# A change to a kernel

A Trainium2 kernel in Tile. Each change is traced through the code before it is run; then its result is given, and at the end why.

## The inputs

From the reference program:

~~~python
D_MODEL = 1024
BATCH = 1
SEQ = 512
DEPTH = 2
GRID_W = 64
CTX_LEN = 256
N_MIXERS = 3
Q_BLOCK = 128
ROPE_THETA = 10000.0
NORM_EPS = 1e-6
N_MOD = 6
MLA_HEADS = 8
MLA_Q_LORA = 512
MLA_KV_LORA = 256
MLA_NOPE = 128
MLA_ROPE = 64
MLA_V = 128
CONV_WIDTH = 3
CONV_DIM = D_MODEL
GQA_HEADS = 16
GQA_KV_HEADS = 8
GQA_HEAD_DIM = 128
MOE_GROUPS = 4
MOE_EXPERTS_PER_GROUP = 8
MOE_EXPERTS = MOE_GROUPS * MOE_EXPERTS_PER_GROUP
MOE_TOP_K = 2
MOE_FF = 512
MOE_BLOCK = 128
kernel_name = "hybrid_mla_conv_gqa_hier_moe_dit"
~~~

The reference program's inputs, by name, type and shape:

~~~text
x: float32 [1, 512, 1024]
c: float32 [1, 1024]
ctx: float32 [1, 256, 1024]
c_ctx: float32 [1024]
w_mod: float32 [2, 1024, 6144]
b_mod: float32 [2, 6144]
norm_mix_g: float32 [2, 1024]
norm_ffn_g: float32 [2, 1024]
mla_w_dq: float32 [1, 1024, 512]
mla_g_q: float32 [1, 512]
mla_w_uq: float32 [1, 512, 1536]
mla_w_dkv: float32 [1, 1024, 320]
mla_g_kv: float32 [1, 256]
mla_w_ukv: float32 [1, 256, 2048]
mla_w_o: float32 [1, 1024, 1024]
conv_w_in: float32 [1, 1024, 3072]
conv_w: float32 [1, 3, 1024]
conv_w_out: float32 [1, 1024, 1024]
gqa_w_qkv: float32 [0, 1024, 4096]
gqa_q_norm_g: float32 [0, 128]
gqa_k_norm_g: float32 [0, 128]
gqa_w_o: float32 [0, 2048, 1024]
moe_w_group: float32 [2, 1024, 4]
moe_b_group: float32 [2, 4]
moe_w_expert: float32 [2, 1024, 32]
moe_b_expert: float32 [2, 32]
moe_w_gate: float32 [2, 32, 1024, 512]
moe_w_up: float32 [2, 32, 1024, 512]
moe_w_down: float32 [2, 32, 512, 1024]
final_norm_g: float32 [1024]
~~~

## The kernel

This version passes the check below. Parts that the changes do not touch are left out, as marked.

~~~python
from contextlib import ExitStack
import numpy as np
import concourse.bass as bass
import concourse.tile as tile
from concourse import mybir
from concourse._compat import with_exitstack
F32 = mybir.dt.float32
F32R = mybir.dt.float32r
BF16 = mybir.dt.bfloat16
I32 = mybir.dt.int32
AF = mybir.ActivationFunctionType
ALU = mybir.AluOpType
AX = mybir.AxisListType.X
PSUM = bass.MemoryType.PSUM
P = 128
D = 1024
SEQ = 512
CTX = 256
NKEY = CTX + SEQ
DEPTH = 2
GRID_W = 64
HEADS = 8
ROPE = 64
NOPE = 128
QL = 512
KVL = 256
EXPERTS = 32
GROUPS = 4
PER = 8
FF = 512
SLOTS = 64
# ... lines 32 to 34 left out
NTAB = 5
C_ID = 0
# ... lines 37 to 49 left out
def _constants():
# ... lines 51 to 67 left out
    for r in range(P):
        a, lo, i = (r % ROPE) // 32, (r % 32) < half, r % half
# ... lines 70 to 74 left out
def backbone(ctx: ExitStack, tc: tile.TileContext, A, out):
    nc = tc.nc
    sync, act, dve, pool, pe = nc.sync, nc.scalar, nc.vector, nc.gpsimd, nc.tensor
    keep = ctx.enter_context(tc.tile_pool(name="keep", bufs=1))
# ... lines 79 to 87 left out
    def split(hi, lo, src, lo_engine=dve):
# ... lines 89 to 112 left out
    ident = kc[:, C_ID:C_ID + P]
    iota = kc[:, C_IOTA:C_IOTA + SEQ]
    i8 = kc[:, C_I8:C_I8 + PER]
    ones = keep.tile([P, P], F32, name="ones")
    dve.memset(ones, 1.0)
    ones_b = keep.tile([P, P], BF16, name="ones_b")
    dve.memset(ones_b, 1.0)
    tri_b = keep.tile([P, P], BF16, name="tri_b")
    bcol = keep.tile([P, DEPTH, 6, 8], F32, name="bcol")
    gcol = keep.tile([P, 2, DEPTH, 8], F32, name="gcol")
    mcol = keep.tile([P, DEPTH, 6, 2, 8], F32, name="mcol")
    R = keep.tile([P, 4, EXPERTS, NTAB], BF16, name="R")
    posm = keep.tile([P, 4, EXPERTS], F32, name="posm")
    novi = keep.tile([1, EXPERTS], I32, name="novi")
    def mod_load(l, g, j):
        wt = wblk(f"wm{l}{g}{j}")
# ... lines 129 to 136 left out
        tps = psum.tile([P, 4, P], F32, tag="s1", name=f"mtp{l}{g}")
# ... lines 138 to 151 left out
    def mod_steps(psum, l, g):
# ... lines 153 to 155 left out
        def step(js):
            mps = psum.tile([P, 512], F32, tag="s1", name=f"mps{l}{g}{js[0]}")
            for j in js:
                mod_product(mps, mv[j], j, j == js[0], j == js[-1])
            m = mps.rearrange("k (p q) -> k p q", q=4)
            if js[0] == 0:
# ... lines 162 to 164 left out
            if js[-1] == 7:
                mod_finish(psum, l, g)
        return load, step
    def diag_rows(diag, col):
        dve.tensor_mul(diag.rearrange("k (p j) -> k p j", j=8),
                       ident.unsqueeze(2).to_broadcast([P, P, 8]),
                       col.unsqueeze(1).to_broadcast([P, P, 8]))
    def rstd_of(sp, ss, n, dim, name):
        v = sp.tile([P, n], F32, tag=f"rv{n}", bufs=2, name=name + "v")
        dve.tensor_scalar(v, ss, 1.0 / dim, EPS, op0=ALU.mult, op1=ALU.add)
        s = sp.tile([P, n], F32, tag=f"rs{n}", bufs=2, name=name + "s")
        act.activation(s, v, AF.Sqrt)
        r = sp.tile([P, n], F32, tag=f"rr{n}", bufs=4, name=name + "r")
        dve.reciprocal(r, s)
# ... lines 179 to 181 left out
        dve.tensor_scalar(t, t, -0.5, 1.5, op0=ALU.mult, op1=ALU.add)
        dve.tensor_mul(r, r, t)
        return r
    def sq_sum(dst, src, width, junk):
        act.activation(junk[:, :width], src, AF.Square, accum_out=dst)
    def transposed(tp, src):
        v = src.rearrange("t (p j) -> t j p", j=8)
        for j in range(8):
            pe.transpose(tp[:, j, :], v[:, j, :], ident)
    gates = {(l, e, i): None for l in range(DEPTH) for e in range(EXPERTS) for i in range(4)}
    downs = {}
    def load_gates(l, n, blk):
        e, h, w = n // 4, n % 4 // 2, ("moe_w_gate", "moe_w_up")[n % 2]
        if e < EXPERTS:
            b = blk(f"gu{l}_{n}", F32).rearrange("p (j f) -> p j f", j=4)
            sync.dma_start(b, A[w][l, e].rearrange("(p j) f -> p j f", j=8)[:, 4 * h:4 * h + 4, :])
            gates[l, e, n % 4] = b
    def load_down(l, e):
        if e < EXPERTS:
            downs[l, e] = []
            for h in range(2):
                b = wblk(f"d{l}_{e}_{h}").rearrange("p (q f) -> p q f", q=2)
                sync.dma_start(b, A["moe_w_down"][l, e][256 * h:256 * h + 256].rearrange("(q p) f -> p q f", q=2))
                downs[l, e].append(b)
    def wo_half(w, nm, dh, rawblk, blk):
        wv = w.rearrange("(k p) f -> p k f", p=P)
        raws, hi, lo, steps = [], [], [], []
        def load():
            for kh in range(2):
                raw = rawblk(f"wo{nm}{dh}{kh}")
                sync.dma_start(raw.rearrange("p (k f) -> p k f", k=4),
                               wv[:, 4 * kh:4 * kh + 4, dh * 512:(dh + 1) * 512])
                raws.append(raw)
        def make(kh, k):
            if k == 0:
                hi.append(blk(f"woh{nm}{dh}{kh}", F32R))
                lo.append(blk(f"wol{nm}{dh}{kh}", F32R))
            s = slice(k * 512, (k + 1) * 512)
            split(hi[kh][:, s], lo[kh][:, s], raws[kh][:, s], pool if k % 2 else dve)
        for kh in range(2):
# ... lines 222 to 228 stand in the diff
        gps = psum.tile([P, D], F32, tag="s2", name=f"g1ps{l}")
        for h in range(2):
            pe.matmul(gps[:, h * 512:(h + 1) * 512], ones, diag[:, h * 512:(h + 1) * 512], start=True, stop=True)
        act.copy(g1, gps)
        opt = big(f"opt{l}").rearrange("p (b f) -> p b f", b=4)
        n = 0
        for dh in range(2):
            wh, wl = halves[dh]
            for t in range(4):
                ps = psum.tile([P, 512], F32, tag="s1", name=f"op{l}{dh}{t}")
                for k in range(8):
# ... lines 240 to 245 stand in the diff
                xs = x[t][:, dh * 512:(dh + 1) * 512]
# ... lines 247 to 265 stand in the diff
            xn = hold["xn"][:, t % 2]
            ss = sp.tile([P, 1], F32, tag="ss1", bufs=4, name=f"fs{l}{t}")
# ... lines 268 to 291 stand in the diff
            def new(*shape):
                n = int(np.prod(shape))
                v = tb[:, at[0]:at[0] + n]
                at[0] += n
                if len(shape) == 2:
                    v = v.rearrange("p (a b) -> p a b", b=shape[1])
# ... lines 298 to 395 stand in the diff
            tA, tB = ozblk(f"mA{l}", F32), ozblk(f"mB{l}", F32)
            xTs = [tA[:, i * 1024:(i + 1) * 1024].rearrange("p (j s) -> p j s", j=8) for i in range(2)]
            yst = mp.tile([P, 2, 512], F32R, name=f"yst{l}")
            ohs = mp.tile([P, 512], F32R, name=f"ohs{l}")
            sl, hT = tB[:, :256], tB[:, 256:512]
            g2 = tB[:, 512:1024]
            xTo = tB[:, 1024:1536].rearrange("p (j s) -> p j s", s=SLOTS)
            ys = tB[:, 1536:2048]
            tab = mp.tile([P, EXPERTS + 1, 2], F32, name=f"tab{l}")
            tabh = mp.tile([P, EXPERTS, 2], F32, name=f"tabh{l}")
            sel = mp.tile([P, 2], F32, name=f"sel{l}")
            NB = 2
            def wgt(name, dt):
                return ozblk(name, dt) if int(name.split("_")[1]) % 11 > 8 else big(name, dt)
            def onehot(pos, first, nb, tag):
                pt = mp.tile([P, 4, nb, SLOTS], BF16, tag=f"pt{nb}", bufs=nb, name=f"pt{l}_{tag}")
                dve.tensor_tensor(pt, pos.unsqueeze(3).to_broadcast([P, 4, nb, SLOTS]),
                                  iota[:, first:first + SLOTS].unsqueeze(1).unsqueeze(1).to_broadcast([P, 4, nb, SLOTS]),
                                  op=ALU.is_equal)
                return pt
            def table(pt, r, nb, c0, tag):
                tb = psum.tile([P, nb, NTAB], F32, tag="xt", name=f"tb{l}_{tag}")
                for i in range(nb):
                    for t in range(4):
                        for h in range(2):
                            pe.matmul(tb[64 * h:64 * h + 64, i, :], pt[:, t, i, :], r[:, t, i, :],
                                      start=t == 0, stop=t == 3, tile_position=(0, 64 * h))
                cc = slice(c0, c0 + nb)
# ... lines 424 to 431 stand in the diff
                            pe.matmul(xt[:, j - js[0], :], part(t, w)[:, j, :], pt[:, t].rearrange("p i s -> p (i s)"),
                                      start=j == js[0] and t == 0 and w == 0, stop=j == js[-1] and t == 3 and w == 2)
                def out_():
                    for j in js:
                        act.activation(dst[:, j, :], xt[:, j - js[0], :], AF.Identity,
                                       bias=mcol[:, l, 3, 0, j:j + 1], scale=mcol[:, l, 4, 0, j:j + 1])
                if not evac:
                    return out_
                out_()
            def gate_up(xT, e, n, gu, between):
                c = FF * n // P
                for j in range(8):
                    for s in range(2):
                        w = gates[l, e, j // 4 * 2 + s]
                        for h in range(P // n):
                            pe.matmul(gu[n * h:n * h + n, s, :], xT[:, j, :n], w[:, j % 4, c * h:c * h + c],
                                      start=j == 0 and s == 0, stop=j == 7 and s == 1, tile_position=(0, n * h))
                    if j in between:
                        between[j]()
                act.activation(sl[:, :c], gu[:, 0, :], AF.Silu)
                dve.tensor_mul(sl[:, :c], sl[:, :c], gu[:, 1, :])
            def h_T(n, tag):
                c = FF * n // P
                tp = psum.tile([P, 256], F32, tag="ht", name=f"htp{l}_{tag}")[:, :c]
                for q in range(c // P):
                    pe.transpose(tp[:, q * P:(q + 1) * P], sl[:, q * P:(q + 1) * P], ident)
                act.copy(hT[:, :c], tp)
            def down(e, n, y):
                d = downs[l, e]
                for i in range(2):
                    for k in ((i, i + 2) if n == SLOTS else (i,)):
                        for h in range(2):
                            for u in (range(1) if n == SLOTS else range(2)):
                                at = 64 * h + n * u
                                s = k % 2 * P + k // 2 * 64 if n == SLOTS else n * (2 * u + k)
                                r = k // 2 if n == SLOTS else u
                                pe.matmul(y[at:at + n, :], hT[:, s:s + n], d[r][:, k % 2, 512 * h:512 * h + 512],
                                          start=k == 0, stop=k == (3 if n == SLOTS else 1), tile_position=(0, at))
            def weighted(y, tw, eng):
                dve.scalar_tensor_tensor(ys, y, tw[:, 1:2], g2, op0=ALU.mult, op1=ALU.mult)
                y0, y1 = yst[:, 0], yst[:, 1]
                act.copy(y0[:64], ys[:64])
                act.copy(y1[64:], ys[64:])
                dve.tensor_scalar(ohs, iota, tw[:, 0:1], None, op0=ALU.is_equal)
                eng.tensor_sub(y0[64:], ys[:64], y0[:64].bitcast(F32))
                eng.tensor_sub(y1[:64], ys[64:], y1[64:].bitcast(F32))
            def combine(ns, tag):
                for n in ns:
                    t, h = n // 2, n % 2
                    cps = psum.tile([P, 512], F32, tag="c", bufs=3, name=f"c{l}_{tag}_{n}")
# ... lines 482 to 484 left out
            def block(e, pos, first, tag):
                pt = onehot(pos, first, 1, tag)
                xr = psum.tile([P, 512], F32, tag="xt", name=f"xr{l}_{tag}")
                for t in range(4):
                    for w in range(3):
                        for h in range(2):
                            pe.matmul(xr[64 * h:64 * h + 64, :], pt[:, t, 0, :], part(t, w)[:, 4 * h:4 * h + 4, :],
                                      start=t == 0 and w == 0, stop=t == 3 and w == 2, tile_position=(0, 64 * h))
                act.copy(ys, xr)
                table(pt, R[:, :, e:e + 1, :], 1, EXPERTS, tag)
                tx = psum.tile([P, 4, 2, SLOTS], F32, tag="ht", name=f"tx{l}_{tag}")
                for j in range(4):
                    pe.transpose(tx[:, j], ys[:, j * P:(j + 1) * P], ident)
                for j in range(4):
                    for h in range(2):
                        k = 4 * h + j
                        act.activation(xTo[:, k, :], tx[:, j, h], AF.Identity,
                                       bias=mcol[:, l, 3, 0, k:k + 1], scale=mcol[:, l, 4, 0, k:k + 1])
                slo, hTo = ys[:, :256], ys[:, 256:]
                for q in range(2):
                    c = slice(q * P, (q + 1) * P)
                    gu = psum.tile([P, 2, P], F32, tag="o" if q == 0 else "c", bufs=1 if q == 0 else 3, name=f"gu{l}_{tag}{q}")
                    for j in range(8):
                        j = 4 * (j % 2) + j // 2
                        for s in range(2):
                            for h in range(2):
                                pe.matmul(gu[64 * h:64 * h + 64, s], xTo[:, j, :],
                                          gates[l, e, j // 4 * 2 + s][:, j % 4, 256 * h + q * P:256 * h + (q + 1) * P],
                                          start=j == 0 and s == 0, stop=j == 7 and s == 1, tile_position=(0, 64 * h))
                    act.activation(slo[:, c], gu[:, 0], AF.Silu)
                    dve.tensor_mul(slo[:, c], slo[:, c], gu[:, 1])
                y = psum.tile([P, 512], F32, tag="ht", name=f"y{l}_{tag}")
                dve.tensor_scalar(ohs, iota, tab[:, EXPERTS, 0:1], None, op0=ALU.is_equal)
                for q in range(2):
                    c = slice(q * P, (q + 1) * P)
                    tp = psum.tile([P, P], F32, tag="xt", name=f"htp{l}_{tag}{q}")
                    pe.transpose(tp, slo[:, c], ident)
                    act.copy(hTo[:, c], tp)
                    for k in (q, q + 2):
                        for h in range(2):
                            pe.matmul(y[64 * h:64 * h + 64, :], hTo[:, q * P + k // 2 * 64:q * P + k // 2 * 64 + 64],
                                      downs[l, e][k // 2][:, k % 2, 512 * h:512 * h + 512],
                                      start=k == 0, stop=k == 3, tile_position=(0, 64 * h))
                y0, y1 = yst[:, 0], yst[:, 1]
                cs = [slice(q * 256, (q + 1) * 256) for q in range(2)]
                for c in cs:
                    dve.scalar_tensor_tensor(ys[:, c], y[:, c], tab[:, EXPERTS, 1:2], g2[:, c], op0=ALU.mult, op1=ALU.mult)
                    act.copy(y0[:64, c], ys[:64, c])
                    act.copy(y1[64:, c], ys[64:, c])
                for c in cs:
                    dve.tensor_sub(y0[64:, c], ys[:64, c], y0[:64, c].bitcast(F32))
                    dve.tensor_sub(y1[:64, c], ys[64:, c], y1[64:, c].bitcast(F32))
                for q, c in enumerate(cs):
                    for t in range(4):
                        cps = psum.tile([P, 2, 256], F32, tag="c", bufs=3, name=f"c{l}_{tag}_{t}{q}")
# ... lines 540 to 543 left out
            def overflow(e, nv):
                with tc.If(nv > 1):
                    block(e, posm[:, :, e:e + 1], SLOTS, f"o{e}")
                    with tc.If(nv > 2):
                        block(e, posm[:, :, e:e + 1], 2 * SLOTS, f"p{e}")
                        with tc.If(nv > 3):
                            po = mp.tile([P, 4, 1], F32, tag="po", name=f"po{l}_{e}")
                            dve.tensor_scalar_add(po, posm[:, :, e:e + 1], -float(2 * SLOTS))
                            with tc.For_i(3, nv, 1):
                                dve.tensor_scalar_add(po, po, -float(SLOTS))
                                block(e, po, 0, f"q{e}")
            pts = {}
            def tables(b):
                es = slice(b * NB, (b + 1) * NB)
                pts[b] = onehot(posm[:, :, es], 0, NB, f"b{b}")
                def rest():
                    table(pts[b], R[:, :, es, :], NB, b * NB, f"b{b}")
                    for g in range(4):
                        dve.tensor_copy(tabh[32 * g:32 * g + 32, es], tab[64 * (g // 2):64 * (g // 2) + 32, es])
# ... lines 563 to 580 stand in the diff
                between, rest = {}, []
                if more:
                    between[1] = lambda: fetch(pts[b + 1], xTs[(b + 1) % 2], range(j0, j0 + 2), f"b{b + 1}n{n}")
                if e:
                    between[3] = lambda: combine(range(3), f"{e - 1}n{n}")
                    between[5] = lambda: combine(range(3, 6), f"{e - 1}n{n}")
                gu = psum.tile([P, 2, 256], F32, tag="gu", name=f"gu{l}_{e}_{n}")[:, :, :FF * n // P]
                gate_up(xTs[b % 2][:, :, SLOTS * i:SLOTS * i + SLOTS], e, n, gu, between)
                dve.tensor_copy(sel, (tab if n == SLOTS else tabh)[:, e])
                if more:
                    evac = fetch(pts[b + 1], xTs[(b + 1) % 2], range(j0 + 2, j0 + 4), f"b{b + 1}n{n}", False)
                h_T(n, f"{e}n{n}")
                if more:
                    evac()
# ... lines 595 to 597 left out
            for e in range(EXPERTS):
                b = e // NB
                nv = nc.values_load(novi[0:1, e:e + 1], min_val=0, max_val=SEQ // SLOTS)
                y = psum.tile([P, 512], F32, tag="y", name=f"y{l}_{e}")
                with tc.If(nv > 0) as many:
                    expert(e, SLOTS, y)
                    overflow(e, nv)
                with many.Else():
                    expert(e, SLOTS // 2, y)
                if e % 2 and b + 2 < EXPERTS // NB:
                    tables(b + 2)()
                weighted(y, sel, pool)
                if e == EXPERTS - 1:
                    combine(range(8), e)
                for n in range(4 * e + 11, 4 * e + 15):
                    load_gates(l, n, wgt)
                load_down(l, e + 3)
    QW = NOPE + ROPE
    KW = KVL + ROPE
    scale = float(QW ** -0.5)
    st_ps = ExitStack()
    psum_ = st_ps.enter_context(tc.tile_pool(name="ps0", bufs=1, space=PSUM))
    class _PS:
        def __init__(self, p, n2, n1):
            self.p, self.n = p, {"s2": n2, "s1": n1}
        def tile(self, shape, dt, tag, name):
            return self.p.tile(shape, dt, tag=tag, name=name, bufs=self.n[tag])
    ps0 = _PS(psum_, 2, 4)
# ... lines 626 to 629 left out
    with tc.tile_pool(name="start", bufs=1) as sp:
        x0 = load_x("xa")
        cx = sp.tile([P, 2, D], F32, name="cx")
        sync.dma_start(cx, A["ctx"][0].rearrange("(t p) d -> p t d", p=P))
# ... lines 634 to 636 left out
        for h in range(2):
            raw = wblk(f"wdq{h}")
            sync.dma_start(raw.rearrange("p (j f) -> p j f", j=4),
                           A["mla_w_dq"][0].rearrange("(p j) f -> p j f", j=8)[:, 4 * h:4 * h + 4, :])
            wdq.append(raw)
        sync.dma_start(ks, A["consts"][:, C_KEEP:C_START])
        sync.dma_start(kq, A["consts"][:, C_START:])
        gq = sp.tile([P, QL], F32, name="gq")
# ... lines 645 to 655 left out
        mps = ps0.tile([P, 512], F32, tag="s1", name="mps00")
        xsrc = x0 + [cx[:, 0], cx[:, 1]]
        xn = [sp.tile([P, D], F32, tag="xn", bufs=2, name=f"xn{i}") for i in range(6)]
        for g in ((0, 1), (2, 3), (4, 5)):
            ss = sp.tile([P, 2], F32, tag="ss2", bufs=2, name=f"xss{g[0]}")
# ... lines 661 to 663 left out
            for i in g:
                dve.tensor_scalar_mul(xn[i], xsrc[i], r[:, i % 2:i % 2 + 1])
                tp = ps0.tile([P, 8, P], F32, tag="s2", name=f"xtp{i}")
# ... lines 667 to 682 left out
        def modulated(hi, lo, raw, l, r, j, eng=dve):
            dve.tensor_scalar(raw, raw, mcol[:, l, 1, r, j:j + 1], mcol[:, l, 0, r, j:j + 1], op0=ALU.mult, op1=ALU.add)
            split(hi, lo, raw, eng)
        cq = [ps0.tile([P, 512], F32, tag="s1", name=f"cq{i}") for i in range(4)]
# ... lines 687 to 712 left out
        def cq_norms():
            ss = sp.tile([P, 4], F32, name="cqss")
# ... lines 715 to 720 left out
        def cq_T(t):
            tp = ps0.tile([P, 4, P], F32, tag="s1", name=f"cqtp{t}")
# ... lines 723 to 739 left out
        def ckv_norm(p, os):
            ss = sp.tile([P, 2], F32, tag="ss2", bufs=2, name=f"ckss{p}")
# ... lines 742 to 767 left out
        def ckv_T(t):
            tp = ps0.tile([P, 2, P], F32, tag="s1", name=f"cktp{t}")
# ... lines 770 to 774 left out
        for p in range(3):
            ps = ps0.tile([P, 2, 512], F32, tag="s2", name=f"ckv{p}")
# ... lines 777 to 794 left out
    with tc.tile_pool(name="att", bufs=1) as sp:
# ... lines 796 to 799 left out
        oT = [None] * 4
# ... lines 801 to 824 left out
        def q_nope(h):
            uH, uL, _ = parts[h // 2]
            ps = ps0.tile([P, SEQ], F32, tag="s1", name=f"q{h}")
# ... lines 828 to 831 left out
        def q_rope(hp):
            uH, uL, _ = parts[hp]
            ps = ps0.tile([P, SEQ], F32, tag="s1", name=f"qrp{hp}")
# ... lines 835 to 843 left out
            sw = ps0.tile([P, SEQ], F32, tag="s1", name=f"sw{hp}")
# ... lines 845 to 857 left out
        def values(hp, ts_):
# ... lines 859 to 862 left out
            for t in ts_:
                ps = ps0.tile([P, 2, P], F32, tag="s1", name=f"v{hp}_{t}")
# ... lines 865 to 874 left out
                kps = ps0.tile([P, 512], F32, tag="s1", name=f"k{h}{lo_}")[:, :hi_ - lo_]
# ... lines 876 to 880 left out
        prob, pT = {}, {}
# ... lines 882 to 907 left out
        def prob_T(u):
# ... lines 909 to 914 left out
            for k3 in range(2):
                tp = ps0.tile([P, 3, P], F32, tag="s1", name=f"ptp{u}{k3}")
# ... lines 917 to 924 left out
            av = ps0.tile([P, 256], F32, tag="s1", name=f"av{f}")
# ... lines 926 to 932 left out
        hold = {}
        def rope_a(hp):
            hold[hp] = q_rope(hp)
        def rope_b(hp):
            q_swap(hp, *hold[hp])
# ... lines 938 to 952 left out
        steps = {lg: mod_steps(ps0, *lg) for lg in ((0, 1), (0, 2), (1, 0), (1, 1), (1, 2))}
        before = []
        for u in range(32):
            now, todo = todo[:(2, 2, 1, 1, 2, 1, 1, 1)[u % 8]], todo[(2, 2, 1, 1, 2, 1, 1, 1)[u % 8]:]
            for lg in steps:
                js = [j for l, g, j in before if (l, g) == lg]
                if js:
                    side[u].append(lambda f=steps[lg][1], js=js: f(js))
# ... lines 961 to 971 left out
        for u in range(32 + 1):
# ... lines 973 to 983 left out
                split(*f)
            for f in side[u]:
                f()
            if u == 28:
                wo[0] = wo_half(A["mla_w_o"][0], 0, 0, wblk, wblk)
                wo[0][0]()
            if u >= 30:
                for f in wo[0][1][(u - 30) * 3:(u - 29) * 3]:
                    f()
        split(*attend(15))
    st_kv.close()
    bigp = ctx.enter_context(tc.tile_pool(name="big", bufs=12))
    def big(name, dt=F32):
        return bigp.tile([P, TILE * 4 // mybir.dt.size(dt)], dt, tag="blk", name=name)
# ... lines 998 to 1005 stand in the diff
                    f()
                if t == 3:
# ... lines 1008 to 1031 stand in the diff
            cw = sp.tile([P, 3, 8], F32, name="cw")
            with nc.allow_non_contiguous_dma(reason="3 x 1024 taps"):
                act.dma_start(cw, A["conv_w"][0].rearrange("w (m p) -> p w m", p=P))
            win = A["conv_w_in"][0].rearrange("(p j) f -> p j f", j=8)
            raws = {}
            def load_in(mq):
                for s in (1, 2, 0):
                    for h in range(2):
                        raw = wblk(f"wi{mq}{s}{h}")
                        sync.dma_start(raw.rearrange("p (j f) -> p j f", j=4),
                                       win[:, 4 * h:4 * h + 4, s * D + mq * 512:s * D + (mq + 1) * 512])
                        raws[mq, s, h] = raw.rearrange("p (j m c) -> p j m c", j=4, m=4)
            load_in(0)
            aH = [big(f"a1H{i}", F32R).rearrange("p (j t) -> p j t", j=4) for i in range(2)]
            aL = [big(f"a1L{i}", F32R).rearrange("p (j t) -> p j t", j=4) for i in range(2)]
            xT1 = [big(f"x1T{i}").rearrange("p (j t) -> p j t", j=4) for i in range(2)]
            xnb = [big(f"x1n{i}").rearrange("p (b f) -> p b f", b=2) for i in range(2)]
            for i in range(4):
                xn = xnb[i // 2][:, i % 2]
                ss = sp.tile([P, 1], F32, tag="ss1", bufs=4, name=f"yss{i}")
                sq_sum(ss, x1[i], D, xn)
                r = rstd_of(sp, ss, 1, D, f"yr{i}")
                dve.tensor_scalar_mul(xn, x1[i], r)
                tp = ps1.tile([P, 8, P], F32, tag="s2", name=f"ytp{i}")
                transposed(tp, xn)
                for h in range(2):
                    act.copy(xT1[h][:, :, i * P:(i + 1) * P], tp[:, 4 * h:4 * h + 4, :])
            ws_parts = {}
            def split_in(mm, s):
                w = big(f"wis{mm}{s}", F32R).rearrange("p (w j c) -> p w j c", w=2, j=8)
# ... lines 1062 to 1071 left out
            zT = [None] * 4
            wo1 = None
            for mm in range(8):
                if mm % 2 == 0:
                    zT[mm // 2] = ozblk(f"zT{mm // 2}").rearrange("p (w h t) -> p w h t", w=2, h=2)
                cps = {}
                for s in (1, 2, 0):
                    w = ws_parts[mm, s]
                    ps = ps1.tile([P, SEQ], F32, tag="s1", name=f"bcu{mm}{s}")
                    for j in range(8):
                        mm3(ps, w[:, 0, j], w[:, 1, j], aH[j // 4][:, j % 4, :], aL[j // 4][:, j % 4, :], j == 0, j == 7)
                    cps[s] = ps
# ... lines 1084 to 1087 left out
                if mm == 6:
                    wo1 = wo_half(A["conv_w_out"][0], 1, 0, wblk, wblk)
                    wo1[0]()
                if mm == 7:
                    for f in wo1[1]:
                        f()
                z = sp.tile([P, SEQ], F32, tag="z", name=f"z{mm}")
                act.copy(z, cps[1])
                cu = sp.tile([P, SEQ + 2], F32, tag="cu", name=f"cu{mm}")
                dve.memset(cu[:, 0:1], 0.0)
                dve.memset(cu[:, SEQ + 1:], 0.0)
                dve.tensor_mul(cu[:, 1:SEQ + 1], z, cps[2])
                dve.tensor_scalar_mul(z, cu[:, 0:SEQ], cw[:, 0, mm:mm + 1])
                dve.scalar_tensor_tensor(z, cu[:, 1:SEQ + 1], cw[:, 1, mm:mm + 1], z, op0=ALU.mult, op1=ALU.add)
                dve.scalar_tensor_tensor(z, cu[:, 2:SEQ + 2], cw[:, 2, mm:mm + 1], z, op0=ALU.mult, op1=ALU.add)
# ... lines 1103 to 1111 stand in the diff
        for t in range(4):
            if t % 2 == 0:
                ob = big(f"o{t}").rearrange("p (b f) -> p b f", b=2)
            o = ob[:, t % 2]
            ss = sp.tile([P, 1], F32, tag="ss1", bufs=4, name=f"oss{t}")
            sq_sum(ss, x1[t], D, o)
            r = rstd_of(sp, ss, 1, D, f"or{t}")
            dve.scalar_tensor_tensor(o, x1[t], r, fgr, op0=ALU.mult, op1=ALU.mult)
            sync.dma_start(out[0, t * P:(t + 1) * P, :], o)
_INS = ["x", "c", "ctx", "c_ctx", "w_mod", "b_mod", "norm_mix_g", "norm_ffn_g", "mla_w_dq", "mla_g_q", "mla_w_uq",
        "mla_w_dkv", "mla_g_kv", "mla_w_ukv", "mla_w_o", "conv_w_in", "conv_w", "conv_w_out", "moe_w_group",
        "moe_b_group", "moe_w_expert", "moe_b_expert", "moe_w_gate", "moe_w_up", "moe_w_down", "final_norm_g"]
_OUTS = [((1, SEQ, D), "float32")]
def kernel(**inputs):
    import concourse.bacc as _bacc
# ... lines 1127 to 1129 left out
    for name in _INS:
        a = np.ascontiguousarray(inputs[name])
        arrays[f"in_{name}_dram"] = a
        args[name] = nc.dram_tensor(f"in_{name}_dram", a.shape, mybir.dt.from_np(a.dtype), kind="ExternalInput").ap()
    k = _constants()
    arrays["consts_dram"] = k
    args["consts"] = nc.dram_tensor("consts_dram", k.shape, F32, kind="ExternalInput").ap()
# ... lines 1137 to 1143 left out
~~~

## The check

Each version is built for the chip and then run in the instruction-level simulator with its race detector on. The run must end, and the outputs must be finite and agree with the reference within bounds. A version can fail by a data race, a semaphore race, a deadlock, NaN or inf, wrong values, a read of memory that it has not written, or a refusal by the build. The simulator fills memory that was never written with NaN and refuses most reads of bytes that still belong to an earlier tile. Tile gives a tile its slot at its first write; tiles of one tag take their slots in the order in which the code first writes them, while other ready work may be reordered; a deadlock over slots is found when the kernel is built. The race detector takes semaphore waits and drains, with what follows from them, as order. Queue order serves between TensorE's matmuls and transposes, except in the row-tile case below; on another engine it does not order a compute instruction's write after an earlier compute instruction's read, whatever the distance. It also counts as data races, when nothing orders them, two engines on one PSUM bank and 32-partition quadrant, reads included; two matmuls from different row tiles of one tiling mode into one bank and quadrant; and two Pool instructions in which different Q7 cores both read or both write the same 16 partitions, the cores being counted from each operand's start partition. A wait on an engine's compute instruction covers its earlier compute instructions. Most reads of SBUF or PSUM bytes last written under another tensor's name are refused, padding included.

## Change 1, to the kernel above

~~~diff
--- before.py
+++ after.py
@@ -222,7 +222,7 @@
             for k in range(4):
                 steps.append(lambda kh=kh, k=k: make(kh, k))
         return load, steps, hi, lo
-    def out_projection(psum, sp, l, hi, lo, halves, x, big, per_tile):
+    def out_projection(psum, sp, l, hi, lo, halves, x, big, within, per_tile):
         g1b = big(f"g1{l}")
         g1, diag = g1b[:, :D], g1b[:, D:]
         diag_rows(diag, mcol[:, l, 2, 0, :])
@@ -240,6 +240,8 @@
                     s = slice(k % 4 * 512, (k % 4 + 1) * 512)
                     mm3(ps, hi(k)[:, t * P:(t + 1) * P], lo(k)[:, t * P:(t + 1) * P],
                         wh[k // 4][:, s], wl[k // 4][:, s], k == 0, k == 7)
+                    if k == 6:
+                        within(dh, t)
                 tmp = opt[:, n % 4]
                 n += 1
                 dve.tensor_mul(tmp, ps, g1[:, dh * 512:(dh + 1) * 512])
@@ -247,19 +249,20 @@
                 dve.tensor_add(xs, xs, tmp)
                 per_tile(dh, t)
     def router_parts(psum, sp, l, x, big):
-        wr = sp.tile([P, 8, GROUPS + EXPERTS], F32, tag="wr", name=f"wr{l}")
+        NL = GROUPS + EXPERTS
+        wr = sp.tile([P, 8, NL], F32, tag="wr", name=f"wr{l}")
         act.dma_start(wr[:, :, :GROUPS], A["moe_w_group"][l].rearrange("(p j) f -> p j f", j=8))
         act.dma_start(wr[:, :, GROUPS:], A["moe_w_expert"][l].rearrange("(p j) f -> p j f", j=8))
-        bg = sp.tile([P, GROUPS], F32, tag="bg", name=f"bg{l}")
-        act.dma_start(bg, A["moe_b_group"][l].partition_broadcast(P))
-        be = sp.tile([P, EXPERTS], F32, tag="be", name=f"be{l}")
-        act.dma_start(be, A["moe_b_expert"][l].partition_broadcast(P))
-        lg = sp.tile([P, 4, GROUPS + EXPERTS], F32, tag="lg", name=f"lg{l}")
+        bias = sp.tile([P, NL], F32, tag="bge", name=f"bge{l}")
+        act.dma_start(bias[:, :GROUPS], A["moe_b_group"][l].partition_broadcast(P))
+        act.dma_start(bias[:, GROUPS:], A["moe_b_expert"][l].partition_broadcast(P))
+        lg = sp.tile([P, 4, NL], F32, tag="lg", name=f"lg{l}")
+        one_ = sp.tile([P, 1], F32, tag="one", name=f"one{l}")
         hold = {}
         fparts = [big(f"fp{l}{i}", BF16).rearrange("p (w f) -> p w f", w=4) for i in range(3)]
         def part(t, w):
             return (fparts[t][:, w] if t < 3 else fparts[w][:, 3]).rearrange("k (j p) -> k j p", j=8)
-        def one(t):
+        def norm(t):
             if t == 0:
                 hold["xn"] = big(f"xn{l}").rearrange("p (b f) -> p b f", b=2)
                 hold["fT"] = big(f"fT{l}").rearrange("p (b j t) -> p b j t", b=2, j=8)
@@ -268,24 +271,38 @@
             sq_sum(ss, x[t], D, xn)
             r = rstd_of(sp, ss, 1, D, f"fr{l}{t}")
             dve.tensor_scalar_mul(xn, x[t], r)
+            if t == 3:
+                act.activation(one_, ss, AF.Exp, scale=0.0)
         def parts_of(t):
             v = hold["xn"][:, t % 2].rearrange("k (p j) -> k j p", j=8)
+            eng = pool if t == 3 else dve
             for w in range(3):
-                act.copy(part(t, w), v)
+                if t == 3 and w == 0:
+                    act.copy(part(t, w), v)
+                else:
+                    eng.tensor_copy(part(t, w), v)
                 if w < 2:
-                    dve.tensor_sub(v, v, part(t, w))
-        def two(t):
+                    eng.tensor_sub(v, v, part(t, w))
+        def turn(t):
             xn, fT = hold["xn"][:, t % 2], hold["fT"][:, t % 2]
             tp = psum.tile([P, 8, P], F32, tag="s2", name=f"ftp{l}{t}")
             transposed(tp, xn)
             for j in range(8):
-                act.activation(fT[:, j], tp[:, j, :], AF.Identity,
-                               bias=mcol[:, l, 3, 0, j:j + 1], scale=mcol[:, l, 4, 0, j:j + 1])
-            ps = psum.tile([P, GROUPS + EXPERTS], F32, tag="s1", name=f"lgp{l}{t}")
+                m, b = mcol[:, l, 4, 0, j:j + 1], mcol[:, l, 3, 0, j:j + 1]
+                if j < 4:
+                    act.activation(fT[:, j], tp[:, j, :], AF.Identity, bias=b, scale=m)
+                else:
+                    dve.tensor_scalar(fT[:, j], tp[:, j, :], m, b, op0=ALU.mult, op1=ALU.add)
+        def logits(t):
+            fT = hold["fT"][:, t % 2]
+            ps = psum.tile([P, P], F32, tag="s1", name=f"lgp{l}{t}")
             for j in range(8):
-                pe.matmul(ps, fT[:, j, :], wr[:, j, :], start=j == 0, stop=j == 7)
-            act.copy(lg[:, t, :], ps)
-            parts_of(t)
+                pe.matmul(ps[:NL], wr[:, j, :], fT[:, j, :], start=j == 0, stop=j == 7)
+            lT = sp.tile([P, P], F32, tag="lT", name=f"lT{l}{t}")
+            act.copy(lT[:NL], ps[:NL])
+            pt = psum.tile([P, NL], F32, tag="s1", name=f"lgt{l}{t}")
+            pe.transpose(pt, lT[:NL], ident[:NL, :NL])
+            act.copy(lg[:, t, :], pt)
         def route():
             tb = big(f"rtmp{l}")
             at = [0]
@@ -298,98 +315,102 @@
                 elif len(shape) == 3:
                     v = v.rearrange("p (a b c) -> p a b c", b=shape[1], c=shape[2])
                 return v
-            def softmax(src, w):
-                m, e, s = new(4), new(4, w), new(4)
-                dve.tensor_reduce(m, src, axis=AX, op=ALU.max)
-                dve.tensor_sub(e, src, m.unsqueeze(2).to_broadcast([P, 4, w]))
-                act.activation(e, e, AF.Exp)
-                dve.tensor_reduce(s, e, axis=AX, op=ALU.add)
-                dve.reciprocal(s, s)
-                dve.tensor_mul(e, e, s.unsqueeze(2).to_broadcast([P, 4, w]))
-                return e
-            def first_max(v, w):
-                m, q, k, o = new(4), new(4, w), new(4), new(4, w)
-                dve.tensor_reduce(m, v, axis=AX, op=ALU.max)
-                dve.tensor_tensor(q, v, m.unsqueeze(2).to_broadcast([P, 4, w]), op=ALU.is_lt)
-                iw = i8[:, :w].unsqueeze(1).to_broadcast([P, 4, w])
-                dve.scalar_tensor_tensor(q, q, 100.0, iw, op0=ALU.mult, op1=ALU.add)
-                dve.tensor_reduce(k, q, axis=AX, op=ALU.min)
-                dve.tensor_tensor(o, iw, k.unsqueeze(2).to_broadcast([P, 4, w]), op=ALU.is_equal)
-                return o
-            def dot(a, b, w):
-                t, s = new(4, w), new(4)
-                dve.tensor_mul(t, a, b)
-                dve.tensor_reduce(s, t, axis=AX, op=ALU.add)
-                return s
-            gp = softmax(lg[:, :, :GROUPS], GROUPS)
-            gb = new(4, GROUPS)
-            dve.tensor_add(gb, gp, bg.unsqueeze(1).to_broadcast([P, 4, GROUPS]))
-            gh = first_max(gb, GROUPS)
-            gw = dot(gp, gh, GROUPS)
-            sel, eb = new(4, PER), new(4, PER)
-            big4 = new(4, PER, GROUPS)
-            ghb = gh.unsqueeze(2).to_broadcast([P, 4, PER, GROUPS])
-            dve.tensor_mul(big4, lg[:, :, GROUPS:].rearrange("p t (g e) -> p t e g", g=GROUPS), ghb)
-            dve.tensor_reduce(sel, big4, axis=AX, op=ALU.add)
-            big5 = new(4, PER, GROUPS)
-            dve.tensor_mul(big5, be.rearrange("p (g e) -> p e g", g=GROUPS).unsqueeze(1)
-                           .to_broadcast([P, 4, PER, GROUPS]), ghb)
-            dve.tensor_reduce(eb, big5, axis=AX, op=ALU.add)
-            ep = softmax(sel, PER)
-            dve.tensor_add(eb, eb, ep)
-            o1 = first_max(eb, PER)
-            dve.scalar_tensor_tensor(eb, o1, -1e30, eb, op0=ALU.mult, op1=ALU.add)
-            o2 = first_max(eb, PER)
-            oo = new(4, PER)
-            dve.tensor_add(oo, o1, o2)
-            asg, W = new(4, EXPERTS), new(4, EXPERTS)
-            ghe = gh.unsqueeze(3).to_broadcast([P, 4, GROUPS, PER])
-            def spread(dst, src):
-                dve.tensor_mul(dst.rearrange("p t (g e) -> p t g e", g=GROUPS), ghe,
-                               src.unsqueeze(2).to_broadcast([P, 4, GROUPS, PER]))
-            spread(asg, oo)
-            asg_b = sp.tile([P, 4, EXPERTS], BF16, tag="asgb", name=f"asgb{l}")
-            dve.tensor_copy(asg_b, asg)
+            def wide(v, w):
+                return v.unsqueeze(2).to_broadcast([P, v.shape[1], w])
+            def groups_of(v):
+                return v[:, :, :GROUPS]
+            def experts_of(v):
+                return v[:, :, GROUPS:].rearrange("p t (g e) -> p t g e", g=GROUPS)
+            def both(f, *vs):
+                f(0, GROUPS, *[groups_of(v) for v in vs])
+                f(1, PER, *[experts_of(v) for v in vs])
+            m = [new(4), new(4, GROUPS)]
+            rs = new(4 + 4 * GROUPS)
+            rsum = [rs[:, :4], rs[:, 4:].rearrange("p (t g) -> p t g", g=GROUPS)]
+            prob, sc = new(4, NL), new(4, NL)
+            def bc(i, v, w):
+                return (v.unsqueeze(2).to_broadcast([P, 4, w]) if i == 0
+                        else v.unsqueeze(3).to_broadcast([P, 4, GROUPS, w]))
+            both(lambda i, w, a: dve.tensor_reduce(m[i], a, axis=AX, op=ALU.max), lg)
+            both(lambda i, w, p, a: dve.tensor_sub(p, a, bc(i, m[i], w)), prob, lg)
+            act.activation(prob, prob, AF.Exp)
+            both(lambda i, w, p: dve.tensor_reduce(rsum[i], p, axis=AX, op=ALU.add), prob)
+            dve.reciprocal(rs, rs)
+            both(lambda i, w, p: dve.tensor_mul(p, p, bc(i, rsum[i], w)), prob)
+            dve.tensor_add(sc, prob, bias.unsqueeze(1).to_broadcast([P, 4, NL]))
+            gp, gs = groups_of(prob), groups_of(sc)
+            gq, gh, gk = new(4, GROUPS), new(4, GROUPS), new(4)
+            ep = prob[:, :, GROUPS:]
+            q, o = new(4, GROUPS, PER), [new(4, GROUPS, PER), new(4, GROUPS, PER)]
+            es, k = experts_of(sc), m[1]
+            ie = i8.unsqueeze(1).unsqueeze(1).to_broadcast([P, 4, GROUPS, PER])
+            ig = i8[:, :GROUPS].unsqueeze(1).to_broadcast([P, 4, GROUPS])
+            dve.tensor_reduce(m[0], gs, axis=AX, op=ALU.max)
+            dve.tensor_reduce(m[1], es, axis=AX, op=ALU.max)
+            dve.tensor_tensor(gq, gs, bc(0, m[0], GROUPS), op=ALU.is_lt)
+            dve.tensor_tensor(q, es, bc(1, m[1], PER), op=ALU.is_lt)
+            dve.scalar_tensor_tensor(gq, gq, 100.0, ig, op0=ALU.mult, op1=ALU.add)
+            dve.scalar_tensor_tensor(q, q, 100.0, ie, op0=ALU.mult, op1=ALU.add)
+            dve.tensor_reduce(gk, gq, axis=AX, op=ALU.min)
+            dve.tensor_reduce(k, q, axis=AX, op=ALU.min)
+            dve.tensor_tensor(gh, ig, bc(0, gk, GROUPS), op=ALU.is_equal)
+            dve.tensor_tensor(o[0], ie, bc(1, k, PER), op=ALU.is_equal)
+            dve.scalar_tensor_tensor(es, o[0], -1e30, es, op0=ALU.mult, op1=ALU.add)
+            dve.tensor_mul(gq, gp, gh)
+            dve.tensor_reduce(m[1], es, axis=AX, op=ALU.max)
+            dve.tensor_tensor(q, es, bc(1, m[1], PER), op=ALU.is_lt)
+            dve.scalar_tensor_tensor(q, q, 100.0, ie, op0=ALU.mult, op1=ALU.add)
+            dve.tensor_reduce(k, q, axis=AX, op=ALU.min)
+            dve.tensor_tensor(o[1], ie, bc(1, k, PER), op=ALU.is_equal)
+            dve.tensor_add(q, o[0], o[1])
+            asg = sp.tile([P, 4, EXPERTS], BF16, tag="asg", name=f"asg{l}")
+            dve.tensor_mul(asg.rearrange("p t (g e) -> p t g e", g=GROUPS), q, bc(1, gh, PER))
             pp = psum.tile([P, 4, EXPERTS], F32, tag="s1", name=f"pp{l}")
             for t in range(4):
                 for u in range(t + 1):
-                    pe.matmul(pp[:, t, :], tri_b if u == t else ones_b, asg_b[:, u, :], start=u == 0, stop=u == t)
+                    pe.matmul(pp[:, t, :], tri_b if u == t else ones_b, asg[:, u, :], start=u == 0, stop=u == t)
             cp = psum.tile([1, EXPERTS], F32, tag="s1", name=f"cp{l}")
             for u in range(4):
-                pe.matmul(cp, ones_b[:, :1], asg_b[:, u, :], start=u == 0, stop=u == 3)
-            w1, w2 = dot(ep, o1, PER), dot(ep, o2, PER)
-            wsum = new(4)
-            dve.tensor_add(wsum, w1, w2)
-            dve.reciprocal(wsum, wsum)
-            wt, t2 = new(4, PER), new(4, PER)
-            for w, o, dst in ((w1, o1, wt), (w2, o2, t2)):
-                dve.tensor_mul(w, w, wsum)
-                dve.tensor_mul(w, w, gw)
-                dve.tensor_mul(dst, o, w.unsqueeze(2).to_broadcast([P, 4, PER]))
-            dve.tensor_add(wt, wt, t2)
-            spread(W, wt)
-            left = W
-            for q in range(3):
-                dve.tensor_copy(R[:, :, :, 2 + q], left)
-                if q < 2:
-                    nxt = new(4, EXPERTS)
-                    dve.tensor_sub(nxt, left, R[:, :, :, 2 + q])
-                    left = nxt
+                pe.matmul(cp, ones_b[:, :1], asg[:, u, :], start=u == 0, stop=u == 3)
+            dve.tensor_reduce(gk, gq, axis=AX, op=ALU.add)
+            w = [new(4, GROUPS), new(4, GROUPS)]
+            p4 = ep.rearrange("p t (g e) -> p t g e", g=GROUPS)
+            for i in range(2):
+                dve.tensor_mul(q, p4, o[i])
+                dve.tensor_reduce(w[i], q, axis=AX, op=ALU.add)
             p1 = new(4, EXPERTS)
             dve.scalar_tensor_tensor(p1, pp, 1.0, asg, op0=ALU.add, op1=ALU.mult)
             dve.tensor_scalar_add(posm, p1, -1.0)
-            cmp = new(EXPERTS, PER)[:1]
             cs = new(EXPERTS)[:1]
-            dve.tensor_copy(cs, cp)
-            th = new(PER)[:1]
-            dve.tensor_scalar(th, i8[:1, :], float(SLOTS), 0.0, op0=ALU.mult, op1=ALU.add)
-            dve.tensor_scalar(th[:, :1], th[:, :1], 0.0, float(SLOTS // 2), op0=ALU.mult, op1=ALU.add)
-            dve.tensor_tensor(cmp, cs.unsqueeze(2).to_broadcast([1, EXPERTS, PER]),
-                              th.unsqueeze(1).to_broadcast([1, EXPERTS, PER]), op=ALU.is_gt)
-            dve.tensor_reduce(cs, cmp, axis=AX, op=ALU.add)
-            dve.tensor_copy(novi, cs)
-        return one, two, route, part
-    def moe(l, x, big, part):
+            act.copy(cs, cp)
+            def rest():
+                ws_ = new(4, GROUPS)
+                dve.tensor_add(ws_, w[0], w[1])
+                dve.reciprocal(ws_, ws_)
+                dve.tensor_mul(ws_, ws_, gh)
+                W = q
+                for i in range(2):
+                    dve.tensor_mul(w[i], w[i], ws_)
+                    dve.tensor_mul(w[i], w[i], wide(gk, GROUPS))
+                    dve.tensor_mul(o[i], o[i], bc(1, w[i], PER))
+                dve.tensor_add(W, o[0], o[1])
+                left = W.rearrange("p t g e -> p t (g e)")
+                for n in range(3):
+                    dve.tensor_copy(R[:, :, :, 2 + n], left)
+                    if n < 2:
+                        dve.tensor_sub(left, left, R[:, :, :, 2 + n])
+                cmp = new(EXPERTS, PER)[:1]
+                th = new(PER)[:1]
+                dve.tensor_scalar(th, i8[:1, :], float(SLOTS), 0.0, op0=ALU.mult, op1=ALU.add)
+                dve.tensor_scalar(th[:, :1], th[:, :1], 0.0, float(SLOTS // 2), op0=ALU.mult, op1=ALU.add)
+                dve.tensor_tensor(cmp, cs.unsqueeze(2).to_broadcast([1, EXPERTS, PER]),
+                                  th.unsqueeze(1).to_broadcast([1, EXPERTS, PER]), op=ALU.is_gt)
+                dve.tensor_reduce(cs, cmp, axis=AX, op=ALU.add)
+                dve.tensor_copy(novi, cs)
+                act.activation(cs, cs, AF.Silu)
+            return rest
+        return norm, parts_of, turn, logits, route, part
+    def moe(l, x, big, part, weights):
         with ExitStack() as st:
             psum = st.enter_context(tc.tile_pool(name=f"mps{l}", bufs=1, space=PSUM))
             mp = st.enter_context(tc.tile_pool(name=f"mp{l}", bufs=1))
@@ -424,8 +445,8 @@
                 dve.tensor_reduce(tab[:, cc, 0], tb[:, :, 0:2], axis=AX, op=ALU.add)
                 dve.tensor_scalar_add(tab[:, cc, 0], tab[:, cc, 0], 4096.0)
                 dve.tensor_reduce(tab[:, cc, 1], tb[:, :, 2:5], axis=AX, op=ALU.add)
-            def fetch(pt, dst, js, tag, evac=True):
-                xt = psum.tile([P, len(js), NB * SLOTS], F32, tag="xt", name=f"xt{l}_{tag}_{js[0]}")
+            def fetch(pt, dst, js, tag, evac=True, bank="xt"):
+                xt = psum.tile([P, len(js), NB * SLOTS], F32, tag=bank, name=f"xt{l}_{tag}_{js[0]}")
                 for j in js:
                     for t in range(4):
                         for w in range(3):
@@ -563,18 +584,21 @@
                 return rest
             rest = tables(0)
             for h in range(2):
-                fetch(pts[0], xTs[0], range(4 * h, 4 * h + 4), "b0")
+                fetch(pts[0], xTs[0], range(4 * h, 4 * h + 4), "b0", bank="xt" if h else "o")
+            weights()
             rest()
+            tables(1)()
+            for n in (8, 9, 10):
+                load_gates(l, n, wgt)
             diag = big(f"g2d{l}")[:, :D]
             diag_rows(diag, mcol[:, l, 5, 0, :])
             gps = psum.tile([P, 512], F32, tag="c", bufs=3, name=f"g2ps{l}")
-            for h in range(2):
-                pe.matmul(gps[64 * h:64 * h + 64, :], ones[:, :64], diag[:, h * 512:(h + 1) * 512],
-                          start=True, stop=True, tile_position=(0, 64 * h))
-            act.copy(g2, gps)
-            tables(1)()
-            for n in (8, 9, 10):
-                load_gates(l, n, wgt)
+            def start():
+                for h in range(2):
+                    pe.matmul(gps[64 * h:64 * h + 64, :], ones[:, :64], diag[:, h * 512:(h + 1) * 512],
+                              start=True, stop=True, tile_position=(0, 64 * h))
+                act.copy(g2, gps)
+            start()
             def expert(e, n, y):
                 b, i = e // NB, e % NB
                 more, j0 = b + 1 < EXPERTS // NB, 4 * i
@@ -998,8 +1022,14 @@
     def finish_mixer(psum, sp, l, hi, lo, w, first_half, x):
         load1, steps1, h1, l1 = wo_half(w, l, 1, wblk, big)
         load1()
-        one, two, route, part = router_parts(psum, sp, l, x, big)
+        norm, parts_of, turn, logits, route, part = router_parts(psum, sp, l, x, big)
         work = list(steps1)
+        def within(dh, t):
+            if dh == 1:
+                if t:
+                    turn(t - 1)
+                if t > 1:
+                    logits(t - 2)
         def per_tile(dh, t):
             if dh == 0:
                 for f in work[2 * t:2 * t + 2]:
@@ -1008,24 +1038,26 @@
                     load_down(l, 0)
                     load_down(l, 1)
             else:
-                one(t)
+                norm(t)
                 if t:
-                    two(t - 1)
-        out_projection(psum, sp, l, hi, lo, ((first_half[2], first_half[3]), (h1, l1)), x, big, per_tile)
+                    parts_of(t - 1)
+        out_projection(psum, sp, l, hi, lo, ((first_half[2], first_half[3]), (h1, l1)), x, big, within, per_tile)
         load_down(l, 2)
         for n in range(6):
             load_gates(l, n, big)
-        two(3)
+        turn(3)
+        logits(2)
+        logits(3)
+        parts_of(3)
         for n in range(6, 8):
             load_gates(l, n, big)
-        route()
-        return part
+        return part, route()
     x1 = load_x("xb")
     with tc.tile_pool(name="sm0", bufs=1) as sp:
-        part = finish_mixer(ps0, sp, 0, lambda k: oT[k // 2][:, 0, k % 2, :], lambda k: oT[k // 2][:, 1, k % 2, :],
+        part, rest = finish_mixer(ps0, sp, 0, lambda k: oT[k // 2][:, 0, k % 2, :], lambda k: oT[k // 2][:, 1, k % 2, :],
                      A["mla_w_o"][0], wo[0], x1)
     st_ps.close()
-    moe(0, x1, big, part)
+    moe(0, x1, big, part, rest)
     with tc.tile_pool(name="ps1", bufs=1, space=PSUM) as psum_:
         ps1 = _PS(psum_, 2, 4)
         with tc.tile_pool(name="sm1", bufs=1) as sp:
@@ -1103,9 +1135,9 @@
                 dve.tensor_mul(z, z, cps[0])
                 split(zT[mm // 2][:, 0, mm % 2, :], zT[mm // 2][:, 1, mm % 2, :], z)
         with tc.tile_pool(name="sm1b", bufs=1) as sp:
-            part = finish_mixer(ps1, sp, 1, lambda k: zT[k // 2][:, 0, k % 2, :], lambda k: zT[k // 2][:, 1, k % 2, :],
+            part, rest = finish_mixer(ps1, sp, 1, lambda k: zT[k // 2][:, 0, k % 2, :], lambda k: zT[k // 2][:, 1, k % 2, :],
                          A["conv_w_out"][0], wo1, x1)
-    moe(1, x1, big, part)
+    moe(1, x1, big, part, rest)
     with tc.tile_pool(name="fin", bufs=1) as sp:
         fgr = big("fgr")[:, :D]
         act.dma_start(fgr, A["final_norm_g"].partition_broadcast(P))
~~~

### Trace

1. Hunks in order.
 - `out_projection`: new callback `within(dh, t)` at k == 6, inside an open accumulation in an `s1` bank.
 - `router_parts`: one `bias` tile replaces `bg`/`be`; new `one_` [P,1]; `one`/`two` become `norm`, `turn`, `logits`, `parts_of`; logits are computed transposed through `lT` and a PE transpose.
 - `route`: all four groups are routed at once in `rtmp` (a `big` tile), and a closure `rest` is returned that writes `R` and `novi`.
 - `fetch`: new `bank` argument; the first batch uses tag `o` and then `xt`.
 - `moe` start: `weights()` runs after the fetches; `tables(1)()` and `load_gates` 8, 9, 10 now come before `diag = big(f"g2d{l}")` and `diag_rows`; the g2 matmuls move into `start()`.
 - `finish_mixer` and callers: new order; `part, route()` returned; `rest` passed to `moe`.

2. `within` first. For dh 1 it runs turn(0) at t=1; turn(1), logits(0) at t=2; turn(2), logits(1) at t=3. Then turn(3), logits(2), logits(3), parts_of(3). Does `xn[t%2]` get overwritten early? norm(2) in per_tile(1,2) follows turn(0) and parts_of(0), both issued by per_tile(1,1). norm(3) follows parts_of(1) of per_tile(1,2). `fT` slot 0 is rewritten by turn(2) at t=3, after logits(0) at t=2; slot 1 by turn(3), after logits(1). The semaphores for these come from Tile. Each turn also precedes the in-place subtraction in its own parts_of, so the transposes see the normalised rows.

3. Are the logits operands legal? `pe.matmul(ps[:NL], wr[:, j, :], fT[:, j, :])` gives 36 x 128. `act.copy(lT[:NL], ps[:NL])` writes exactly the 36 rows that the transpose reads. `ident[:NL, :NL]` is 36 x 36, and the output is [128, 36]. Each is under one 2 KiB bank. The `s1` tag has 4 slots: the open `op`, `lgp` and `lgt` make three. The `turn` evacuations are shared between ACT and DVE on one tile's banks, which Tile's bank tracking serialises. The pool subtractions in parts_of(3) touch SBUF only, as the Trainium skill's PSUM page demands of GpSimd.

4. Does `rtmp` overflow? Float counts: m 4+16, rs 20, prob and sc 144 each, gq/gh/gk 36, q and o 384, w 32, p1 128, cs 32, making 940; `rest` adds 16+256+8, making 1220. The tile has at least 2048 floats, since `tA[:, i * 1024:(i + 1) * 1024]` takes two such pieces from a block of this kind and `g1b` takes two of D=1024.

5. Values in `route`. Each group's first and second maxima are formed, then `asg` masks with `gh`. In `rest`, `ws_ = 1/(w0+w1)` is masked by `gh`, and each `w[i]` is multiplied by it and by `gk`, the chosen group's probability. That is the old formula with the group mask applied later. `gk` is reused as the group weight only after `gh` has been formed from it. `k = m[1]` is overwritten by a reduce after its old value was consumed by `q`.

6. Does `rest` read anything of a closed pool? It reads w, gh, gk, o, q, cs (all in `rtmp`, pool `big`), `i8` and `R`. `asg`, in the closed `sm` pool, is last read by `p1` before that. The table of block 0 is computed by moe's own `rest()`, after `weights()`. `novi` is loaded in the expert loop, after it too.

7. `fetch` with bank `o`: [128, 4, 128] fp32 is 2 KiB, one bank. Printed moe tags are xt, ht, gu, y, o and c with 3: eight banks, as before.

8. Now the `blk` slots: `bigp = ...(name="big", bufs=12)`, one tag. First writes in code order in finish_mixer: g1, opt, four woh/wol, xn, fT, fp0, fp1, fp2, which is 11; then gates 0 to 5. g1, opt and the four wo blocks go free when the projection ends, so after gates 0-5 there are 11 live: xn, fT, three fp, six gates. Gates 6 and 7 come after parts_of(3), so xn and fT can go free. That leaves fp0-2 plus gates 0-7, 11 tiles. `rtmp` is the twelfth.

9. `rtmp` lives into `moe` until `weights()`. Between `rtmp` and `weights()` no `big` tile is first written: tA and tB are `ozblk`, and the tables use `mp`. So `rtmp` itself goes free after `rest`.

10. Next are `load_gates(l, n, wgt)` for 8, 9, 10. `int(name.split("_")[1]) % 11 > 8` is 8, 9, 10 > 8: gate 8 goes to `big`, gates 9 and 10 to `ozblk`. Gate 8 takes the slot that `rtmp` left. Live: fp0-2, gates 0-8, exactly 12.

11. Then `diag_rows(diag, ...)` first writes `g2d`, the thirteenth. Who can give it a slot? fp0-2 are read by every later `fetch`, by `block`, and so until late in the loop. Gates 0-3 are last read by expert 0, gates 4-7 by expert 1, gate 8 by expert 2. So `g2d` needs expert 0 to end.

12. Can expert 0 end without g2? `gate_up` itself does not read g2. But gates 0-3 are also read in `overflow(e, nv)`, inside `with tc.If(nv > 0)`, and `block` there has `g2[:, c]` in its `scalar_tensor_tensor`. g2 comes from `act.copy(g2, gps)`, and gps from the matmuls on `diag`. An If is scheduled as one unit, so expert 0's unit depends on g2, g2 on `g2d`, and `g2d` on a slot that this unit frees.

13. Could `g2d` go ahead of gate 8? Tiles of a tag are first written in code order, and the new code writes gate 8 first. Before the change, `diag` was first written ahead of gates 8-10: 11 live plus `g2d` made 12, and the g2 matmuls freed its slot for gate 8. The moved lines took that away. Layer 0 already meets it, whatever the routing.

14. Weighing: the arithmetic, PSUM tags and moved reads close by steps 2 to 7. The slot cycle of steps 10 to 13 holds on every schedule, and is expected when the kernel is built, before any numbers exist. The count rests on printed `big` calls; the lines left out could alter it only by adding tiles, which would not free a slot. The forecast is a deadlock.

Verdict before the run: it deadlocks (chance of passing: 5 in 100).

### Result

The version was refused by the build.

~~~text
AssertionError: scalar_tensor_tensor: in1 lowers to [[653, 128], [0, 4], [0, 4], [1, 8]], which has 3 free dimensions of more than one element; the compiler back end takes at most two besides the partition dimension (contiguous dimensions merge: slice or rearrange the operand so that they do, or issue one scalar_tensor_tensor per outer index) (the compiler back end: "ScalarTensorTensor instruction requires 2D or 3D inputs")
  line 1173, in kernel: backbone(tc, args, *outs)
  line 1057, in backbone: part, rest = finish_mixer(ps0, sp, 0, lambda k: oT[k // 2][:, 0, k % 2, :], lambda k: oT[k // 2][:, 1, k % 2, :],
  line 1054, in finish_mixer: return part, route()
  line 353, in route: dve.scalar_tensor_tensor(q, q, 100.0, ie, op0=ALU.mult, op1=ALU.add)
~~~

## Trying a fix

The message refuses in1 of `dve.scalar_tensor_tensor(q, q, 100.0, ie, op0=ALU.mult, op1=ALU.add)`. `ie` broadcasts `i8` twice, so beside 128 partitions it lowers to [0, 4], [0, 4], [1, 8]: three free dimensions where two are allowed. The change's new all-groups `ie` set this off; the call for the second maximum repeats it. A repair can use one 16-count group dimension for `q` and `i8`. The `es` update has its groups contiguous and is written flat too. `tensor_tensor` keeps its four-dimensional views, a form the old route already used. The build stopped before reaching what steps 10 to 13 found: gate 8 takes the twelfth `blk` slot, so `g2d` waits on expert 0, which needs `g2`. Loading gates 8 to 10 after `start()` lets `g2d` come first and hand its slot on.

~~~diff
--- before.py
+++ after.py
@@ -346,4 +346,6 @@
             ie = i8.unsqueeze(1).unsqueeze(1).to_broadcast([P, 4, GROUPS, PER])
             ig = i8[:, :GROUPS].unsqueeze(1).to_broadcast([P, 4, GROUPS])
+            qf = q.rearrange("p t g e -> p (t g) e")
+            ief = i8.unsqueeze(1).to_broadcast([P, 4 * GROUPS, PER])
             dve.tensor_reduce(m[0], gs, axis=AX, op=ALU.max)
             dve.tensor_reduce(m[1], es, axis=AX, op=ALU.max)
@@ -351,14 +353,15 @@
             dve.tensor_tensor(q, es, bc(1, m[1], PER), op=ALU.is_lt)
             dve.scalar_tensor_tensor(gq, gq, 100.0, ig, op0=ALU.mult, op1=ALU.add)
-            dve.scalar_tensor_tensor(q, q, 100.0, ie, op0=ALU.mult, op1=ALU.add)
+            dve.scalar_tensor_tensor(qf, qf, 100.0, ief, op0=ALU.mult, op1=ALU.add)
             dve.tensor_reduce(gk, gq, axis=AX, op=ALU.min)
             dve.tensor_reduce(k, q, axis=AX, op=ALU.min)
             dve.tensor_tensor(gh, ig, bc(0, gk, GROUPS), op=ALU.is_equal)
             dve.tensor_tensor(o[0], ie, bc(1, k, PER), op=ALU.is_equal)
-            dve.scalar_tensor_tensor(es, o[0], -1e30, es, op0=ALU.mult, op1=ALU.add)
+            ef = sc[:, :, GROUPS:]
+            dve.scalar_tensor_tensor(ef, o[0].rearrange("p t g e -> p t (g e)"), -1e30, ef, op0=ALU.mult, op1=ALU.add)
             dve.tensor_mul(gq, gp, gh)
             dve.tensor_reduce(m[1], es, axis=AX, op=ALU.max)
             dve.tensor_tensor(q, es, bc(1, m[1], PER), op=ALU.is_lt)
-            dve.scalar_tensor_tensor(q, q, 100.0, ie, op0=ALU.mult, op1=ALU.add)
+            dve.scalar_tensor_tensor(qf, qf, 100.0, ief, op0=ALU.mult, op1=ALU.add)
             dve.tensor_reduce(k, q, axis=AX, op=ALU.min)
             dve.tensor_tensor(o[1], ie, bc(1, k, PER), op=ALU.is_equal)
@@ -589,6 +592,4 @@
             rest()
             tables(1)()
-            for n in (8, 9, 10):
-                load_gates(l, n, wgt)
             diag = big(f"g2d{l}")[:, :D]
             diag_rows(diag, mcol[:, l, 5, 0, :])
@@ -600,4 +601,6 @@
                 act.copy(g2, gps)
             start()
+            for n in (8, 9, 10):
+                load_gates(l, n, wgt)
             def expert(e, n, y):
                 b, i = e // NB, e % NB
~~~

Every `scalar_tensor_tensor` in `route` now has at most two free dimensions, with the same elements paired. The slot count is 11 live tiles plus `g2d`, which is 12, and the g2 matmuls free it for gate 8. No tile or PSUM bank is added. The remaining risk is another refusal further on, since the build stopped early in `route`: the partial-row transpose, pool casts or left-out space totals. A pass is more likely than not. Chance of passing: 77 in 100.

The patched version passed the check.

The run confirms that the patched version builds and passes (it was not run on a chip). The patch cures the fault and gives up only the earlier place of the loads of gates 8 to 10. The flat `ef` form and the moved loads were not tested alone, so neither is proven necessary. The old route's four-dimensional views fed `tensor_mul` and `tensor_reduce`; `tensor_tensor` takes such views in `onehot`.

## Why change 1 failed

The deciding rule comes from the build's message: `scalar_tensor_tensor` takes at most two free dimensions of more than one element, and two step-0 dimensions were left unmerged here, though contiguous ones merge. Before the change `first_max` took either the four group scores or the eight expert scores of the chosen group, with `iw` at `[P, 4, w]`, so its operands stayed within the limit.

On a chip. The build refuses this version, so no program exists and nothing reaches a chip.

The trace in hindsight. Step 5 is where it went wrong. It checked the formula of `route` and never lowered its operands. Step 3 asked about legality only for the logits. `ie` was printed with shape [P, 4, GROUPS, PER]; writing out its steps would have shown the operand to be too deep for a `scalar_tensor_tensor`. The original kernel gave a hint: the broadcasts with three free dimensions in its `route`, as in `spread`, went only to `tensor_mul`.

The slot cycle of steps 8 to 13 was not reached, because building stopped in `route`, before `moe`. Its count of 13 `big` tiles holds on recounting, but no run shows it. The patched version lacks it, since `g2d` is the twelfth tile there. Even if real, it came second: the refusal arises earlier, while the code is being traced.

Step 2 is slightly off: `turn(0)` is issued by `within(1, 1)`, not by `per_tile(1, 1)`; the order it relied on stands. Step 3 is off on the `turn` evacuations: j 0 to 3 fill one 2 KiB bank, read by ACT, and j 4 to 7 the next, read by DVE, so the two engines share no bank that needs serialising.

To carry over. When a change batches a vector computation over one more axis, write out the steps and counts of every tensor operand of each `scalar_tensor_tensor`, broadcasts included: the build accepts at most two free dimensions of more than one element after merging, and two step-0 dimensions stood unmerged here.
